# A change to a kernel

A Trainium2 kernel in raw Bass. Each change is traced through the code before it is run; then its result is given, and at the end why.

## The inputs

From the reference program:

~~~python
D_MODEL = 1024
BATCH = 1
SEQ = 512
DEPTH = 2
DEC_BATCH = 8
DEC_SEQ = 8
PAST_LEN = 2048
PAGE_SIZE = 128
N_A_LAYERS = DEPTH // 2
N_B_LAYERS = DEPTH - N_A_LAYERS
D_FF = 2816
EXPAND = 2
D_INNER = EXPAND * D_MODEL
SSM_HEAD_DIM = 64
SSM_HEADS = D_INNER // SSM_HEAD_DIM
SSM_GROUPS = 4
SSM_D_STATE = 128
CONV_WIDTH = 4
CONV_DIM = D_INNER + 2 * SSM_GROUPS * SSM_D_STATE
D_IN_PROJ = D_INNER + CONV_DIM + SSM_HEADS
SSD_CHUNK = 128
WINDOW = 128
ATT_HEAD_DIM = 64
N_Q_HEADS = D_MODEL // ATT_HEAD_DIM
N_KV_HEADS = 4
Q_PER_KV = N_Q_HEADS // N_KV_HEADS
NORM_EPS = 1e-5
kernel_name = 'hybrid_ssd_swa_yoco_step'
_drawn_inputs = setup_inputs
def setup_inputs(seed: int = 0) -> dict:
    key = jax.random.key(seed)
    ks = iter(jax.random.split(key, 32))
    f32 = jnp.float32
    def nrm(shape, scale):
        return jax.random.normal(next(ks), shape, f32) * scale
    def gain(shape):
        return 1.0 + 0.05 * jax.random.normal(next(ks), shape, f32)
    dt0 = jnp.exp(jax.random.uniform(next(ks), (N_A_LAYERS, SSM_HEADS), f32,
                                     math.log(1e-3), math.log(1e-1)))
    return {
        'x_prompt': nrm((BATCH, SEQ, D_MODEL), 1.0),
        'x_sample': nrm((DEC_BATCH, DEC_SEQ, D_MODEL), 1.0),
        'state_ssm': nrm((N_A_LAYERS, DEC_BATCH, SSM_HEADS, SSM_HEAD_DIM, SSM_D_STATE), 0.1),
        'state_conv': nrm((N_A_LAYERS, DEC_BATCH, CONV_WIDTH - 1, CONV_DIM), 1.0),
        'cache_k_win': nrm((DEC_BATCH, WINDOW, N_KV_HEADS, ATT_HEAD_DIM), 1.0),
        'cache_v_win': nrm((DEC_BATCH, WINDOW, N_KV_HEADS, ATT_HEAD_DIM), 1.0),
        'ffn1_norm': gain((DEPTH, D_MODEL)),
        'ffn1_w_gu': nrm((DEPTH, D_MODEL, 2 * D_FF), D_MODEL ** -0.5),
        'ffn1_w_down': nrm((DEPTH, D_FF, D_MODEL), D_FF ** -0.5),
        'mix_norm': gain((DEPTH, D_MODEL)),
        'ffn2_norm': gain((DEPTH, D_MODEL)),
        'ffn2_w_gu': nrm((DEPTH, D_MODEL, 2 * D_FF), D_MODEL ** -0.5),
        'ffn2_w_down': nrm((DEPTH, D_FF, D_MODEL), D_FF ** -0.5),
        'ssm_w_in': nrm((N_A_LAYERS, D_MODEL, D_IN_PROJ), D_MODEL ** -0.5),
        'ssm_conv_w': jax.random.uniform(next(ks), (N_A_LAYERS, CONV_WIDTH, CONV_DIM), f32, -0.5, 0.5),
        'ssm_conv_b': nrm((N_A_LAYERS, CONV_DIM), 0.02),
        'ssm_dt_bias': dt0 + jnp.log(-jnp.expm1(-dt0)),
        'ssm_a_log': jnp.log(jax.random.uniform(next(ks), (N_A_LAYERS, SSM_HEADS), f32, 1.0, 16.0)),
        'ssm_d': gain((N_A_LAYERS, SSM_HEADS)),
        'ssm_gate_norm': gain((N_A_LAYERS, D_INNER)),
        'ssm_w_out': nrm((N_A_LAYERS, D_INNER, D_MODEL), D_INNER ** -0.5),
        'kv_norm': gain((D_MODEL,)),
        'w_kv': nrm((D_MODEL, 2 * N_KV_HEADS * ATT_HEAD_DIM), D_MODEL ** -0.5),
        'attn_w_q': nrm((N_B_LAYERS, D_MODEL, N_Q_HEADS * ATT_HEAD_DIM), D_MODEL ** -0.5),
        'attn_sinks': nrm((N_B_LAYERS, N_Q_HEADS), 0.5),
        'attn_w_o': nrm((N_B_LAYERS, N_Q_HEADS * ATT_HEAD_DIM, D_MODEL), (N_Q_HEADS * ATT_HEAD_DIM) ** -0.5),
        'final_norm': gain((D_MODEL,)),
    }
def setup_inputs(seed=0):
    import zlib
    import numpy as np
    out = dict(_drawn_inputs(seed))
    spreads = {}
    factors = {'ffn2_norm': 2.807, 'attn_sinks': 3.584}
    for name, (base, spread) in spreads.items():
        noise = np.random.default_rng([zlib.crc32(name.encode()), seed]).standard_normal(out[name].shape)
        drawn = base * np.exp(spread * noise) if base else spread * noise
        out[name] = __import__('jax').numpy.asarray(drawn.astype(out[name].dtype))
    for name, factor in factors.items():
        out[name] = (out[name] * factor).astype(out[name].dtype)
    return out
~~~

## The kernel

This version passes the check below. Parts that the changes do not touch are left out, as marked.

~~~python
from contextlib import ExitStack
import numpy as np
import concourse.bass as bass
from concourse import mybir
F32 = mybir.dt.float32
F32R = mybir.dt.float32r
ALU = mybir.AluOpType
ACT = mybir.ActivationFunctionType
P = 128
D_MODEL, D_FF = 1024, 2816
SEQ, DEC_BATCH, DEC_SEQ = 512, 8, 8
S = DEC_BATCH * DEC_SEQ
T = SEQ + S
HALF = T // 2
NK = D_MODEL // P
NF = D_FF // P
D_INNER, HEADS, HEAD_DIM, GROUPS, D_STATE = 2048, 32, 64, 4, 128
CONV = 4
NX = D_INNER // P
NXBC = NX + 2 * GROUPS
L = 128
NC = SEQ // L
KVH, QH, HD, WINDOW = 4, 16, 64, 128
EPS = 1e-5
UNIT = 8
PAST = 2048
G_FFN1, G_MIX, G_FFN2, G_KV, G_FINAL = 0, 16, 32, 48, 56
G_GATE, G_D, G_CONVB, G_CONVW = 64, 80, 96, 120
NPARAM = G_CONVW + CONV * NXBC
C_ONES, C_IDENT, C_TRI, C_STRICT, C_TRI_S, C_STRICT_S, C_BLOCK = 0, 128, 256, 384, 512, 577, 641
NCONST = 649
KS = WINDOW + DEC_SEQ
# ... lines 33 to 40 left out
def unit_plan():
    plan, n = {}, 0
    for name, units in [("gu0", 2 * NF), ("down0", NK * 3), ("dt", 1), ("bc", 2 * GROUPS), ("xz", 2 * NX),
# ... lines 44 to 46 left out
        n += units
    plan["end"] = n
    return plan
# ... lines 50 to 56 stand in the diff
        m += tiles
    return plan
TILE = tile_plan()
XG = {"gu0": 0, "dt": 1, "gu1": 2, "kv": 3, "gu2": 4, "q": 5, "gu3": 6}
NORM = {"gu0": 0, "dt": 1, "gu1": 2, "kv": 3, "q": 4, "gu3": 5, "final": 6}
# ... lines 62 to 70 left out
def build(nc, w, x_in, params, consts, att_consts, dt_params, conv_state, ssm_state, ssm_state_t, cache_kt, cache_v,
          cache_kv, y_out, ssm_p_out, ssm_s_out, conv_p_out, conv_s_out, kwin_p_out, vwin_p_out, kv_kept_out,
          kv_new_out):
    with ExitStack() as ctx:
        sb = Map(nc, SBUF_BASE)
        x = sb("x", [P, NK, T])
        xhi = sb("xhi", [P, NK, T], F32R)
        xlo = sb("xlo", [P, NK, T], F32R)
        wraw = [sb(f"wraw{s}", [P, UNIT * P]) for s in range(2)]
# ... lines 80 to 84 left out
        sqsum = sb("sqsum", [P, T])
        sq = sb("sq", [P, T])
        arena = sb.at
        ffn = Map(nc, arena)
        hhi = ffn("hhi", [P, NF, T], F32R)
        hlo = ffn("hlo", [P, NF, T], F32R)
        gate = ffn("gate", [P, T])
# ... lines 92 to 97 stand in the diff
        Btm = mam("Btm", [P, GROUPS, NC + 1, P])
        cbm = mam("cbm", [P, GROUPS, T])
        Bm = mam("Bm", [S, DEC_BATCH, P])
        E = mam("E", [P, 2, ES])
# ... lines 102 to 114 left out
        gsum = mam("gsum", [P, GROUPS, T])
# ... lines 116 to 124 left out
        dts = [pre(f"dts{i}", [HEADS, T]) for i in range(5)]
        dtprm = pre("dtprm", [HEADS, 4])
        post = Map(nc, arena)
        ylo = post("ylo", [P, NX, T], F32R)
        yhi = post("yhi", [P, NX, T], F32R)
        ybuf = nc.alloc_sbuf_tensor_at("ybuf", [P, NK, T], F32, offset=arena)
        KVT = ffn("KVT", [P, 4, T])
# ... lines 132 to 135 left out
        VT = att("VT", [P, NC, KVH * HD])
# ... lines 137 to 146 left out
        PT = att("PT", [P, 2, 2 * NC - 1, P])
# ... lines 148 to 156 left out
        psum = ctx.enter_context(nc.psum_tensor("psum", [P, 8, 512], F32))
# ... lines 158 to 160 left out
        def sem(name):
            return ctx.enter_context(nc.semaphore(name))
        raw_loaded = [sem("raw_loaded0"), sem("raw_loaded1")]
        weights_hi = sem("weights_hi")
# ... lines 165 to 171 stand in the diff
        squared = sem("squared")
        sumsq = sem("sumsq")
# ... lines 174 to 177 left out
        silu_ready = sem("silu_ready")
# ... lines 179 to 213 left out
        y_step = sem("y_step")
# ... lines 215 to 218 left out
        gvar, gstd, grstd = sem("gvar"), sem("gstd"), sem("grstd")
        yn_ready, y_hi, y_lo = sem("yn_ready"), sem("y_hi"), sem("y_lo")
# ... lines 221 to 223 left out
        def halves(ap):
            return ap.rearrange("p (a n) -> p a n", a=2)
# ... lines 226 to 245 left out
        def column(at, c, stride=1):
            return prm[:, at + c * stride:at + c * stride + 1] if isinstance(c, int) else prm[:, bass.ds(c * stride + at, 1)]
        def acol(at, head):
            return attc[:, at + head:at + head + 1] if isinstance(head, int) else attc[:, bass.ds(head + at, 1)]
# ... lines 250 to 257 stand in the diff
                    sp.wait_ge(weights_lo, 2 * i + s + 1)
                    sp.dma_start(wraw[s][:], w[2 * i + 2 + s]).then_inc(raw_loaded[s], 16)
            for n in range(2 * pairs + 2, PLAN["end"]):
# ... lines 261 to 269 left out
        def _(pe):
            def unit(n, step, width, pair, hi, lo, k0, start, stop, k_wait=None, norm_after=None, used=None):
# ... lines 272 to 274 left out
                for k in range(width):
# ... lines 276 to 278 left out
                    for i, (wt, m) in enumerate(products):
                        for half in range(2):
                            last = pe.matmul(acc[:, 2 * pair + half, 0:HALF], wt[s][:, k * P:(k + 1) * P],
                                             m[:, k0 + k, half * HALF:(half + 1) * HALF],
                                             start=start and k == 0 and i == 0,
# ... lines 284 to 290 stand in the diff
                s = n % 2
                if part == 0:
                    pe.wait_ge(weights_lo, n + step + 1)
                for k in range(4 * part, 4 * part + 4):
                    for i, (wt, m) in enumerate(((whi, rhs[0]), (whi, rhs[1]), (wlo, rhs[0]))):
                        for half in range(2):
                            last = pe.matmul(acc[:, 2 * pair + half, 0:HALF], wt[s][:, k * P:(k + 1) * P],
                                             m[:, k, half * HALF:(half + 1) * HALF],
                                             start=k == 0 and i == 0, stop=k == NK - 1 and i == 2)
                if part == 1:
                    last.then_inc(units_done, 1)
# ... lines 302 to 309 left out
            def gate_up(ph, with_norm=True):
                n, m = PLAN[ph], TILE[ph]
                def body(i, first=False):
                    for u in range(2):
                        pe.wait_ge(evicted, m + 2 * i + u + 1)
                        unit(n + u, 2 * i, NK, (m + u) % 2, xhi, xlo, 0, True, True,
                             (xg_lo, NK * XG[ph]) if first and u == 0 else None,
                             norm_after=NORM[ph] if first and u == 0 and with_norm else None)
                body(0, True)
                with pe.Fori(1, NF) as i:
# ... lines 320 to 335 stand in the diff
                n, m = PLAN["kv"], TILE["kv"]
                for c in range(4):
                    pe.wait_ge(evicted, m + c + 1)
                    unit(n + c, 0, NK, (m + c) % 2, xhi, xlo, 0, True, True,
# ... lines 340 to 357 stand in the diff
                    for c in range(NC):
# ... lines 359 to 429 left out
            def heads():
                n, m = PLAN["xz"], TILE["xz"]
                def body(p, g, first=False, project=True, stats=None):
# ... lines 433 to 440 left out
                    if project:
                        pe.wait_ge(evicted, m + 2 * j + 3)
                        if stats is not None:
                            group_sum(stats, 0)
                            pe.wait_ge(gvar, stats + 1)
                        half_unit(n + 1, 2 * j, 0, 0)
                    turn_states(p)
# ... lines 448 to 456 stand in the diff
                half_unit(n + 1, 0, 0, 0)
                half_unit(n + 1, 0, 0, 1)
# ... lines 459 to 462 left out
                with pe.Fori(1, GROUPS - 1) as g:
                    with pe.Fori(0, 4) as q:
                        body(g * 4 + q, g)
                with pe.Fori(0, GROUPS - 1) as q:
# ... lines 467 to 480 stand in the diff
                for c in range(2):
# ... lines 482 to 485 left out
                for c in range(4):
                    last = pe.transpose(bank[7][0:S, c * P:(c + 1) * P], KVT[:, c, SEQ:T], ident)
# ... lines 488 to 522 left out
                def body(g, kp, first=False):
                    j = 2 * g + kp
                    pe.wait_ge(evicted, m + j + (1 if first else 2))
                    unit(n + kp, 2 * g, NK, 0, xhi, xlo, 0, True, True, (xg_lo, NK * XG["q"]) if first else None,
                         norm_after=NORM["q"] if first else None)
                    if first:
                        turn_keys_values()
                        pe.wait_ge(kv_kept, 3)
                    else:
                        turn_probs(j - 1)
                    scores(j, kp)
                    if not first:
                        weigh_values(j - 1, 1 - kp)
# ... lines 536 to 591 left out
        def _(act):
            act.dma_start(prm[:], params).then_inc(prm_loaded, 16)
            act.dma_start(cst[:], consts).then_inc(c_loaded, 16)
            def split_hi(n, step):
                act.wait_ge(raw_loaded[n % 2], 16 * (n // 2 + 1) + 8 * step)
                if n >= 2:
                    act.wait_ge(units_done, n + step - 1)
                act.activation(whi[n % 2][:], wraw[n % 2][:], ACT.Copy).then_inc(weights_hi, 1)
# ... lines 600 to 602 left out
            def std(e):
                act.wait_ge(var_ready, e + 1)
                act.activation(rstd[:], rstd[:], ACT.Sqrt).then_inc(std_ready, 1)
# ... lines 606 to 614 stand in the diff
                    split_hi(n + 3, 2 * i)
                    act.wait_ge(h_ready, NF * before + i + 1)
                    act.activation(hhi[:, i, :], hidden[:], ACT.Copy).then_inc(h_hi, 1)
# ... lines 618 to 620 left out
            def residual(ph, per, gain, last=False):
                n, m = PLAN[ph], TILE[ph]
                def body(i, splits=2 * per):
                    for d in range(2):
                        for a in range(per):
                            if per * d + a < splits:
                                split_hi(n + 2 + per * d + a, 2 * per * i)
                        if gain is not None:
                            act.wait_ge(evicted, m + 2 * i + d + 3)
                            gained(2 * i + d, gain)
                with act.Fori(0, NK // 2 - 1) as i:
                    body(i)
                body(NK // 2 - 1, 2 * per - 2 if last else 2 * per)
            def conv_act(c):
                act.wait_ge(conv_step, 4 * c + 4)
# ... lines 636 to 643 stand in the diff
                    if c:
# ... lines 645 to 650 left out
            def softplus(part):
# ... lines 652 to 658 stand in the diff
                    act.activation(e[:], e[:], ACT.Exp, scale=-1.0).then_inc(dt_act, 1)
# ... lines 660 to 684 left out
            def heads():
                n = PLAN["xz"]
                def z_act(j):
                    act.wait_ge(evicted, TILE["xz"] + 2 * j + 4)
                    act.wait_ge(conv_done, 2 * (j + 2 * GROUPS) + 2)
                    act.activation(th[:, 0:T], yall[:, j, :], ACT.Tanh).then_inc(z_tanh, 1)
                def body(p, first=False, project=True, stats=None):
                    j = p + 1
# ... lines 693 to 698 stand in the diff
                    if project:
                        act.wait_ge(z_ready, j)
# ... lines 701 to 708 stand in the diff
                split_hi(n + 3, 0)
# ... lines 710 to 716 left out
            def group_std(g):
                act.wait_ge(gvar, g + 1)
                act.activation(gsum[:, g, :], gsum[:, g, :], ACT.Sqrt).then_inc(gstd, 1)
# ... lines 720 to 736 stand in the diff
                    else:
                        act.wait_ge(units_done, n + 4)
                    gained(k, gain)
            def attention():
# ... lines 741 to 760 left out
                def out_hi(j):
                    act.wait_ge(pv_done, j + 1)
# ... lines 763 to 771 stand in the diff
                        act.activation(Kwin[:], bank[6][:, 0:2 * P], ACT.Copy).then_inc(kv_kept, 1)
                        act.activation(kvsam[:], bank[7][0:S, :], ACT.Copy).then_inc(kv_kept, 1)
# ... lines 774 to 797 left out
            def sample_attention():
# ... lines 799 to 805 left out
                for kp in range(2):
                    act.activation(ohi[:, kp:NK:2, SEQ:T].rearrange("p g (b t) -> p g b t", b=DEC_BATCH),
                                   bank[3][:, 256 * kp:256 * kp + 256].rearrange("p (b g t) -> p g b t", b=DEC_BATCH, g=4),
# ... lines 809 to 818 stand in the diff
# ... lines 819 to 832 left out
        def _(dve):
            dve.sem_inc(evicted, 2)
            def split_lo(n, step):
                dve.wait_ge(weights_hi, n + step + 1)
                dve.tensor_tensor(wlo[n % 2][:], wraw[n % 2][:], whi[n % 2][:].bitcast(F32),
                                  ALU.subtract).then_inc(weights_lo, 1)
# ... lines 839 to 843 left out
            def rms(e):
                dve.wait_ge(norm_sum, e + 1)
                dve.tensor_scalar(halves(rstd[:]), nrm[:, :, 0:HALF], 1.0 / D_MODEL, EPS, ALU.mult,
                                  ALU.add).then_inc(var_ready, 1)
                dve.wait_ge(std_ready, e + 1)
                dve.reciprocal(rstd[:], rstd[:]).then_inc(rstd_ready, 1)
                dve.wait_ge(rstd_ready, e + 1)
            def hidden_lo(before, i):
                dve.wait_ge(h_hi, NF * before + i + 1)
                dve.tensor_tensor(hlo[:, i, :], hidden[:], hhi[:, i, :].bitcast(F32),
                                  ALU.subtract).then_inc(h_lo, 1)
# ... lines 855 to 866 stand in the diff
                    dve.wait_ge(units_done, n + 2 * i + 2)
                    dve.tensor_tensor(halves(up[:]), out_of((m + 1) % 2), halves(rstd[:]), ALU.mult).then_inc(evicted, 1)
                    dve.wait_ge(silu_ready, NF * before + i + 1)
                    dve.wait_ge(evicted, m + 2 * i + 4)
                    dve.tensor_tensor(hidden[:], silu[:], up[:], ALU.mult).then_inc(h_ready, 1)
                body(0, True)
# ... lines 873 to 879 stand in the diff
                        for a in range(per):
                            if per * d + a < splits:
# ... lines 882 to 888 stand in the diff
                        else:
                            dve.scalar_tensor_tensor(tile, out_of((m + d) % 2), scale, tile, ALU.mult,
                                                     ALU.add).then_inc(evicted, 1)
# ... lines 892 to 899 left out
            def conv_in(c, ci, pair, last_inc=evicted):
                dve.wait_ge(conv_saved, 2 * ci)
                seqs = cbuf[:, 3 + SEQ:CBUF].rearrange("p (b r) -> p b r", b=DEC_BATCH)
                dve.tensor_copy(seqs[:, :, 0:3], cstate[:, c, :, :])
                dve.tensor_tensor(cbuf[:, 3:3 + HALF], acc[:, 2 * pair, 0:HALF], rstd[:, 0:HALF], ALU.mult)
                dve.tensor_tensor(cbuf[:, 3 + HALF:3 + SEQ], acc[:, 2 * pair + 1, 0:SEQ - HALF], rstd[:, HALF:SEQ],
                                  ALU.mult)
                dve.tensor_tensor(seqs[:, :, 3:3 + DEC_SEQ],
                                  acc[:, 2 * pair + 1, SEQ - HALF:HALF].rearrange("p (b t) -> p b t", b=DEC_BATCH),
                                  rstd[:, SEQ:T].rearrange("p (b t) -> p b t", b=DEC_BATCH), ALU.mult).then_inc(evicted, 1)
# ... lines 910 to 918 left out
            def conv_out(out, ci):
# ... lines 920 to 922 left out
                dve.scalar_tensor_tensor(out[:, SEQ:T].rearrange("p (b t) -> p b t", b=DEC_BATCH), seq_rows(th), 1.0,
# ... lines 924 to 933 stand in the diff
                        dve.wait_ge(st_loaded, 32)
# ... lines 935 to 953 stand in the diff
                    dve.wait_ge(dt_dve, 2)
                    dve.scalar_tensor_tensor(e[:], u[:], -1.0, e[:], ALU.add, ALU.subtract).then_inc(dt_dve, 1)
# ... lines 956 to 979 left out
            def heads():
# ... lines 981 to 987 stand in the diff
                    dt = dT[:, :, 0:HEADS].rearrange("p c (j h) -> p c j h", h=2)[:, :, p, :]
# ... lines 989 to 991 left out
                    dve.tensor_tensor(xdt[0:S, NC, :].rearrange("p (h d) -> p h d", h=2),
# ... lines 993 to 998 stand in the diff
# ... lines 999 to 1023 left out
                def z_out(j):
                    dve.wait_ge(units_done, n + 2 * j + 2)
                    dve.scalar_tensor_tensor(halves(yall[:, j, :]), out_of(0), 0.5, halves(rstd[:]), ALU.mult,
                                             ALU.mult).then_inc(evicted, 1)
                def z_gate(j):
# ... lines 1029 to 1037 stand in the diff
                        split_lo(n + 2, 2 * j)
                    if stats is not None:
# ... lines 1040 to 1051 left out
                    if project:
# ... lines 1053 to 1056 left out
                        split_lo(n + 3, 2 * j)
# ... lines 1058 to 1067 stand in the diff
                split_lo(n + 2, 0)
# ... lines 1069 to 1074 left out
                with dve.Fori(1, 4) as p:
                    body(p, 0)
# ... lines 1077 to 1116 stand in the diff
                n, m = PLAN["q"], TILE["q"]
                def softmax_in(g, kp):
# ... lines 1119 to 1142 left out
                def out_lo(j):
                    dve.wait_ge(o_hi, j + 1)
                    dve.tensor_tensor(olo[:, j, 0:SEQ], bank[6][:, :], ohi[:, j, 0:SEQ].bitcast(F32),
                                      ALU.subtract).then_inc(o_lo, 1)
# ... lines 1147 to 1153 stand in the diff
                        dve.wait_ge(scores_done, 2 * j)
# ... lines 1155 to 1162 stand in the diff
                        out_lo(j - 1)
# ... lines 1164 to 1189 left out
            def sample_attention():
                for kp in range(2):
                    dve.wait_ge(o_hi, NK + kp + 1)
                    dve.wait_ge(o_hi, NK + 2)
                    dve.tensor_tensor(olo[:, kp:NK:2, SEQ:T].rearrange("p g (b t) -> p g b t", b=DEC_BATCH),
                                      bank[3][:, 256 * kp:256 * kp + 256].rearrange("p (b g t) -> p g b t", b=DEC_BATCH, g=4),
                                      ohi[:, kp:NK:2, SEQ:T].bitcast(F32).rearrange("p g (b t) -> p g b t", b=DEC_BATCH),
                                      ALU.subtract).then_inc(o_lo, 1)
            dve.wait_ge(prm_loaded, 16)
# ... lines 1199 to 1207 stand in the diff
            heads()
# ... lines 1209 to 1223 left out
        @block.gpsimd
# ... lines 1225 to 1235 stand in the diff
                    pool.wait_ge(sumsq, NK * e + k)
                    pool.tensor_tensor(sq[:], x[:, k, :], x[:, k, :], ALU.mult).then_inc(squared, 1)
                    pool.wait_ge(squared, (NK - 1) * e + k)
                    pool.tensor_tensor(sqsum[:], sqsum[:], sq[:], ALU.add).then_inc(sumsq, 1)
# ... lines 1240 to 1263 left out
            def seg_operands(p):
# ... lines 1265 to 1269 left out
                pool.tensor_tensor(segLs[:], strict_s.unsqueeze(1).to_broadcast([S, 2, S]),
# ... lines 1271 to 1277 stand in the diff
                    pool.tensor_tensor(yd[:], xs[:], column(G_D, p).to_broadcast([P, T]), ALU.mult).then_inc(skip_ready, 1)
# ... lines 1279 to 1292 left out
                    if more:
                        pool.wait_ge(hs_stored, 16 * p + 16)
# ... lines 1295 to 1300 stand in the diff
                    pool.tensor_tensor(sq[:], yall[:, p, :], yall[:, p, :], ALU.mult).then_inc(ysq, 1)
# ... lines 1302 to 1316 left out
                with pool.Fori(1, GROUPS - 1) as g:
                    sequence_b(g)
# ... lines 1319 to 1327 stand in the diff
                pool.wait_ge(cnew_stored, 32)
                pool.wait_ge(hp_stored, 16 * NX)
# ... lines 1330 to 1336 left out
            def attention():
# ... lines 1338 to 1352 left out
                with pool.Fori(0, NK) as j:
                    scale(j)
                pool.wait_ge(new_stored, 16)
# ... lines 1356 to 1362 stand in the diff
            for c in range(2 * GROUPS):
# ... lines 1364 to 1383 left out
def units(w):
    K, M = w.shape
    kt = K // P
    kp = -(-kt // UNIT) * UNIT
    out = np.zeros((M // P, kp // UNIT, P, UNIT, P), w.dtype)
    v = w.reshape(kt, P, M // P, P).transpose(2, 1, 0, 3)
    for a in range(kp // UNIT):
        n = min(UNIT, kt - a * UNIT)
        out[:, a, :, :n] = v[:, :, a * UNIT:a * UNIT + n]
    return out.reshape(-1, P, UNIT * P)
# ... lines 1394 to 1400 left out
def kernel(**inputs):
    import concourse.bacc as bacc
    from concourse.bass_utils import run_bass_kernel_spmd
    I = {k: np.asarray(v) for k, v in inputs.items()}
    G = QH // KVH
    w_in = I["ssm_w_in"][0]
# ... lines 1407 to 1418 stand in the diff
    params = np.zeros((P, NPARAM), np.float32)
    for at, v in ((G_FFN1, I["ffn1_norm"]), (G_MIX, I["mix_norm"]), (G_FFN2, I["ffn2_norm"]), (G_KV, I["kv_norm"]),
# ... lines 1421 to 1478 left out
~~~

## The check

Each version is built for the chip and then run in the instruction-level simulator with its race detector on. The run must end, and the outputs must be finite and agree with the reference within bounds. A version can fail by a data race, a semaphore race, a deadlock, NaN or inf, wrong values, a read of memory that it has not written, or a refusal by the build. The simulator fills memory that was never written with NaN and refuses most reads of bytes that still belong to an earlier tile.

## Change 1, to the kernel above

~~~diff
--- before.py
+++ after.py
@@ -50,7 +50,7 @@
 PLAN = unit_plan()
 def tile_plan():
     plan, m = {}, 0
-    for name, tiles in [("gu0", 2 * NF), ("down0", NK), ("dt", 2), ("bc", 2 * GROUPS), ("xz", 2 * NX), ("out", NK),
+    for name, tiles in [("gu0", 2 * NF), ("down0", NK), ("dt", 1), ("bc", 2 * GROUPS + 1), ("xz", 2 * NX), ("out", NK),
                         ("gu1", 2 * NF), ("down1", NK), ("kv", 4), ("gu2", 2 * NF), ("down2", NK), ("q", NK),
                         ("o", NK), ("gu3", 2 * NF), ("down3", NK)]:
         plan[name] = m
@@ -92,6 +92,7 @@
         silu = ffn("silu", [P, T])
         up = ffn("up", [P, T])
         hidden = ffn("hidden", [P, T])
+        firstsq = nc.alloc_sbuf_tensor_at("firstsq", [P, NK - 1, T], F32, offset=arena + 4 * T * (NF - NK + 1))
         mam = Map(nc, arena)
         yall = mam("yall", [P, NX, T])
         CT = mam("CT", [P, GROUPS, T])
@@ -165,7 +166,8 @@
         weights_lo = sem("weights_lo")
         units_done = sem("units_done")
         evicted = sem("evicted")
-        x_loaded, prm_loaded, c_loaded = sem("x_loaded"), sem("prm_loaded"), sem("c_loaded")
+        x_loaded = [sem(f"x_loaded{k}") for k in range(NK)]
+        prm_loaded, c_loaded = sem("prm_loaded"), sem("c_loaded")
         xg_hi = sem("xg_hi")
         xg_used = sem("xg_used")
         xg_lo = sem("xg_lo")
@@ -250,8 +252,10 @@
         @block.sync
         def _(sp):
             sp.dma_start(wraw[0][:], w[0]).then_inc(raw_loaded[0], 16)
-            sp.dma_start(x[:], x_in).then_inc(x_loaded, 16)
-            sp.dma_start(wraw[1][:], w[1]).then_inc(raw_loaded[1], 16)
+            for k in range(NK):
+                sp.dma_start(x[:, k, :], x_in[:, k, :]).then_inc(x_loaded[k], 16)
+                if k == 1:
+                    sp.dma_start(wraw[1][:], w[1]).then_inc(raw_loaded[1], 16)
             pairs = (PLAN["end"] - 2) // 2
             with sp.Fori(0, pairs) as i:
                 for s in range(2):
@@ -284,7 +288,7 @@
                                              stop=stop and k == width - 1 and i == 2)
                     if used is not None and k < width - 1:
                         last.then_inc(used, 1)
-                    if norm_after is not None and k == 5:
+                    if norm_after is not None and k == 6:
                         norm(norm_after)
                 last.then_inc(units_done, 1)
             def half_unit(n, step, pair, part, rhs=(xhi, xlo)):
@@ -320,16 +324,21 @@
                     body(i)
             def residual(ph, widths, hi, lo, ready, before, kwise=False):
                 n, m, per = PLAN[ph], TILE[ph], len(widths)
-                def body(i, first=False):
+                def body(i):
                     for d in range(2):
                         pe.wait_ge(evicted, m + 2 * i + d + 1)
                         for a, width in enumerate(widths):
                             if not kwise:
                                 pe.wait_ge(ready, before + UNIT * a + width)
                             unit(n + per * d + a, 2 * per * i, width, (m + d) % 2, hi, lo, UNIT * a, a == 0,
-                                 a == per - 1, (ready, before + UNIT * a) if first and d == 0 and kwise else None)
+                                 a == per - 1)
                 if kwise:
-                    body(0, True)
+                    for a, width in enumerate(widths):
+                        for d in range(2):
+                            unit(n + 2 * a + d, 0, width, d, hi, lo, UNIT * a, a == 0, a == per - 1,
+                                 (ready, before + UNIT * a) if d == 0 else None)
+                            if a == d == 0:
+                                group_sum(GROUPS - 1, 6)
                 with pe.Fori(1 if kwise else 0, NK // 2) as i:
                     body(i)
             def key_value():
@@ -340,18 +349,18 @@
                          (xg_lo, NK * XG["kv"]) if c == 0 else None, norm_after=NORM["kv"] if c == 0 else None,
                          used=xg_used if c == 3 else None)
             def b_and_c():
-                pe.wait_ge(evicted, TILE["dt"] + 2)
-                unit(PLAN["dt"], 0, NK, 1, xhi, xlo, 0, True, True, (xg_lo, NK * XG["dt"]), norm_after=NORM["dt"])
+                pe.wait_ge(evicted, TILE["dt"] + 1)
+                unit(PLAN["dt"], 0, NK, 0, xhi, xlo, 0, True, True, (xg_lo, NK * XG["dt"]), norm_after=NORM["dt"])
                 for c in range(2 * GROUPS):
                     pe.wait_ge(evicted, TILE["bc"] + c + 1)
-                    unit(PLAN["bc"] + c, 0, NK, c % 2, xhi, xlo, 0, True, True)
+                    unit(PLAN["bc"] + c, 0, NK, (c + 1) % 2, xhi, xlo, 0, True, True)
             def b_c_products():
                 pe.wait_ge(rstd_ready, NORM["dt"] + 1)
                 for g in range(GROUPS):
                     b = 2 + 3 * (g % 2)
                     pe.wait_ge(conv_done, 2 * (GROUPS + g) + 2)
                     if g == 0:
-                        pe.wait_ge(evicted, TILE["xz"] + 2)
+                        pe.wait_ge(evicted, TILE["xz"] + 3)
                     if g >= 2:
                         pe.wait_ge(b_kept, 2 * g - 2)
                         pe.wait_ge(cb_kept, 2 * g - 2)
@@ -448,9 +457,9 @@
                     if project:
                         half_unit(n + 1, 2 * j, 0, 1)
                     outputs(p, g)
-                pe.wait_ge(evicted, m + 1)
-                half_unit(n, 0, 0, 0)
-                half_unit(n, 0, 0, 1)
+                pe.wait_ge(evicted, m)
+                half_unit(n, 0, 1, 0)
+                half_unit(n, 0, 1, 1)
                 b_c_products()
                 turn_dt()
                 pe.wait_ge(evicted, m + 3)
@@ -467,14 +476,14 @@
                     body(q + 12, GROUPS - 1, stats=q)
                 body(NX - 1, GROUPS - 1, project=False)
             def group_sum(g, b):
+                if b == 6:
+                    pe.wait_ge(y_step, 5 * NX)
                 pe.wait_ge(gsum_step, 4 * g + 4)
                 for half in range(2):
                     last = pe.matmul(psum[:, b + half, 0:HALF], cst[:, C_ONES:C_ONES + P],
                                      gsum[:, g, half * HALF:(half + 1) * HALF], start=True, stop=True)
                 last.then_inc(gnorm_sum, 1)
             def mixer_out():
-                pe.wait_ge(y_step, 5 * NX)
-                group_sum(GROUPS - 1, 6)
                 pe.wait_ge(evicted, TILE["out"] + 2)
                 residual("out", [NK, NK], yhi, ylo, y_lo, 0, kwise=True)
             def turn_keys_values():
@@ -606,9 +615,9 @@
             def gate_up(ph, before, with_norm=True):
                 n, m = PLAN[ph], TILE[ph]
                 def body(i, first=False):
-                    split_hi(n + 2, 2 * i)
                     if first and with_norm:
                         std(NORM[ph])
+                    split_hi(n + 2, 2 * i)
                     act.wait_ge(evicted, m + 2 * i + 3)
                     act.wait_ge(h_ready, NF * before + i)
                     act.activation(silu[:], gate[:], ACT.Silu).then_inc(silu_ready, 1)
@@ -636,8 +645,8 @@
                 act.activation(th[:, 0:CLEN], cacc[:, 0:CLEN], ACT.Tanh).then_inc(conv_tanh, 1)
             def b_and_c():
                 n = PLAN["bc"]
+                std(NORM["dt"])
                 split_hi(PLAN["dt"] + 2, 0)
-                std(NORM["dt"])
                 for c in range(2 * GROUPS):
                     split_hi(n + c + 2, 0)
                     act.wait_ge(evicted, TILE["bc"] + c + 3)
@@ -652,7 +661,7 @@
                 s1, e, u, ln, r = dts
                 if part == 0:
                     act.wait_ge(st_loaded, 32)
-                    act.wait_ge(evicted, TILE["dt"] + 4)
+                    act.wait_ge(evicted, TILE["dt"] + 3)
                     act.activation(e[:], s1[:], ACT.Abs, bias=dtprm[:, 0:1]).then_inc(dt_act, 1)
                     act.activation(dtprm[:, 2:3], dtprm[:, 1:2], ACT.Exp).then_inc(dt_act, 1)
                     act.wait_ge(dt_act, 1)
@@ -693,6 +702,8 @@
                     exponentials(p, first)
                     if project:
                         split_hi(n + 2, 2 * j)
+                    if stats is not None:
+                        group_std(stats)
                     act.wait_ge(h_turned, p + 1)
                     act.activation(hT[:], bank[5][:, 0:(NC - 1) * P].rearrange("p (c n) -> p c n", c=NC - 1),
                                    ACT.Copy).then_inc(hT_ready, 1)
@@ -701,8 +712,6 @@
                         conv_act(j + 2 * GROUPS)
                         split_hi(n + 3, 2 * j)
                         z_act(j)
-                    if stats is not None:
-                        group_std(stats)
                 split_hi(n + 2, 0)
                 keep_b()
                 conv_act(2 * GROUPS)
@@ -720,17 +729,16 @@
             def mixer_out(gain):
                 act.wait_ge(ssd_done, NX)
                 for p in range(NX):
-                    if p == 6:
+                    if p == 8:
                         group_std(GROUPS - 1)
                     act.wait_ge(yn_ready, p + 1)
-                    act.activation(yhi[:, p, :], yall[:, p, :], ACT.Copy).then_inc(y_hi, 1)
+                    act.activation(yhi[:, p, :], yall[:, p, :], ACT.Copy, scale=column(G_GATE, p)).then_inc(y_hi, 1)
                 residual("out", 2, gain)
             def key_value(gain):
                 n = PLAN["kv"]
+                std(NORM["kv"])
                 for c in range(4):
                     split_hi(n + c + 2, 0)
-                    if c == 0:
-                        std(NORM["kv"])
                 for k in range(NK):
                     if k < NK - 1:
                         act.wait_ge(xg_used, k + 1)
@@ -763,9 +771,10 @@
                     act.activation(ohi[:, j, 0:SEQ], bank[6][:, :], ACT.Copy).then_inc(o_hi, 1)
                 def body(g, kp, first=False):
                     j = 2 * g + kp
+                    if first:
+                        std(NORM["q"])
                     split_hi(n + 2 + kp, 2 * g)
                     if first:
-                        std(NORM["q"])
                         act.wait_ge(kv_turned, 1)
                         act.activation(VT[:].rearrange("p b v -> p (b v)").rearrange("p (a n) -> p a n", a=2), psum[:, 2:4, :],
                                        ACT.Copy).then_inc(kv_kept, 1)
@@ -809,10 +818,15 @@
                                    ACT.Copy).then_inc(o_hi, 1)
             act.wait_ge(prm_loaded, 16)
             split_hi(0, 0)
-            split_hi(1, 0)
-            act.wait_ge(x_loaded, 16)
             for k in range(NK):
+                act.wait_ge(x_loaded[k], 16)
                 gained(k, G_FFN1)
+                if k == 0:
+                    act.activation(sqsum[:], x[:, 0, :], ACT.Square).then_inc(sumsq, 1)
+                else:
+                    act.activation(firstsq[:, k - 1, :], x[:, k, :], ACT.Square).then_inc(squared, 1)
+                if k == 1:
+                    split_hi(1, 0)
             gate_up("gu0", 0)
             residual("down0", 3, G_MIX)
             b_and_c()
@@ -855,12 +869,16 @@
             def gate_up(ph, before, with_norm=True):
                 n, m = PLAN[ph], TILE[ph]
                 def body(i, first=False):
-                    split_lo(n + 2, 2 * i)
                     if first and with_norm:
                         rms(NORM[ph])
+                    else:
+                        split_lo(n + 2, 2 * i)
                     dve.wait_ge(units_done, n + 2 * i + 1)
-                    dve.wait_ge(silu_ready, NF * before + i)
+                    if before or not first:
+                        dve.wait_ge(silu_ready, NF * before + i)
                     dve.tensor_tensor(halves(gate[:]), out_of(m % 2), halves(rstd[:]), ALU.mult).then_inc(evicted, 1)
+                    if first and with_norm:
+                        split_lo(n + 2, 2 * i)
                     if not first:
                         hidden_lo(before, i - 1)
                     split_lo(n + 3, 2 * i)
@@ -873,7 +891,7 @@
                 with dve.Fori(1, NF) as i:
                     body(i)
                 hidden_lo(before, NF - 1)
-            def residual(ph, per, gain, q, scale=None, last=False):
+            def residual(ph, per, gain, q, scale=None, last=False, kwise=False):
                 n, m = PLAN[ph], TILE[ph]
                 def body(i, first=False, splits=2 * per):
                     for d in range(2):
@@ -882,7 +900,8 @@
                                 split_lo(n + 2 + per * d + a, 2 * per * i)
                             if a == 0 and not (first and d == 0) and gain is not None:
                                 gained_lo(2 * i + d - 1, gain, q)
-                        dve.wait_ge(units_done, n + 2 * per * i + per * d + per)
+                        dve.wait_ge(units_done, n + 2 * per - 1 + d if first and kwise
+                                    else n + 2 * per * i + per * d + per)
                         tile = halves(x[:, 2 * i + d, :])
                         if scale is None:
                             dve.tensor_tensor(tile, out_of((m + d) % 2), tile, ALU.add).then_inc(evicted, 1)
@@ -924,10 +943,9 @@
                                          seq_rows(cacc), ALU.add, ALU.mult).then_inc(conv_done, 1)
             def b_and_c():
                 n, m = PLAN["bc"], TILE["bc"]
-                dve.sem_inc(evicted, 1)
-                split_lo(PLAN["dt"] + 2, 0)
                 rms(NORM["dt"])
                 evict_dt()
+                split_lo(PLAN["dt"] + 2, 0)
                 for c in range(2 * GROUPS):
                     if c == 0:
                         split_lo(n + c + 2, 0)
@@ -935,19 +953,19 @@
                         dve.wait_ge(cleared, 5)
                         dve.wait_ge(conv_prm, 1)
                     dve.wait_ge(units_done, n + c + 1)
-                    conv_in(NX + c, c, c % 2)
+                    conv_in(NX + c, c, (c + 1) % 2)
                     conv_taps(NX + c, c, m + c, on_act=True)
                     conv_out(BT[:, c, :] if c < GROUPS else CT[:, c - GROUPS, :], c)
                     if c in (1, 3):
                         softplus(c // 2)
             def evict_dt():
                 dve.wait_ge(units_done, PLAN["dt"] + 1)
-                dve.tensor_tensor(halves(dts[0][:]), psum[0:HEADS, 2:4, 0:HALF],
+                dve.tensor_tensor(halves(dts[0][:]), psum[0:HEADS, 0:2, 0:HALF],
                                   halves(rstd[0:HEADS, :]), ALU.mult).then_inc(evicted, 1)
             def softplus(part):
                 s1, e, u, ln, r = dts
                 if part == 0:
-                    dve.wait_ge(evicted, TILE["dt"] + 4)
+                    dve.wait_ge(evicted, TILE["dt"] + 3)
                     dve.wait_ge(dt_act, 3)
                     dve.tensor_scalar(s1[:], s1[:], dtprm[:, 0:1], 0.0, ALU.add, ALU.max).then_inc(dt_dve, 1)
                     dve.tensor_scalar(u[:], e[:], 1.0, None, ALU.add).then_inc(dt_dve, 1)
@@ -981,7 +999,7 @@
                 n, m = PLAN["xz"], TILE["xz"]
                 def by_head(buf):
                     return buf.rearrange("p c (h d) -> p c h d", h=2)
-                def weighted(p, first):
+                def weighted(p, first, finish):
                     dve.wait_ge(x_turned, p + 1)
                     if not first:
                         dve.wait_ge(ssd_done, p)
@@ -993,6 +1011,8 @@
                                       bank[7][0:S, 0:P].rearrange("p (h d) -> p h d", h=2),
                                       dt[0:S, NC, :].unsqueeze(2).to_broadcast([S, 2, HEAD_DIM]),
                                       ALU.mult).then_inc(xdt_ready, 1)
+                    if finish is not None:
+                        group_rstd(finish)
                     dve.wait_ge(decay_ready, 5 * p + 3)
                     dve.wait_ge(xdt_ready, 2 * p + 2)
                     to_end = E[:, :, L - 1:SEQ:L].rearrange("p h c -> p c h")
@@ -1029,9 +1049,9 @@
                     dve.wait_ge(z_tanh, j + 1)
                     dve.scalar_tensor_tensor(yall[:, j, :], th[:, 0:T], 1.0, yall[:, j, :], ALU.add,
                                              ALU.mult).then_inc(z_ready, 1)
-                def body(p, g, first=False, project=True, stats=None):
+                def body(p, g, first=False, project=True, stats=None, finish=None):
                     j = p + 1
-                    weighted(p, first)
+                    weighted(p, first, finish)
                     if project:
                         dve.wait_ge(units_done, n + 2 * j + 1)
                         conv_in(j, j + 2 * GROUPS, 0)
@@ -1058,10 +1078,9 @@
                     gated(p)
                     if project:
                         z_gate(j)
-                    if stats is not None:
-                        group_norm(stats)
+                dve.sem_inc(evicted, 1)
                 dve.wait_ge(units_done, n + 1)
-                conv_in(0, 2 * GROUPS, 0)
+                conv_in(0, 2 * GROUPS, 1)
                 mask_cb()
                 conv_taps(0, 2 * GROUPS, m)
                 dve.wait_ge(weights_lo, n + 2)
@@ -1077,40 +1096,42 @@
                 with dve.Fori(1, GROUPS - 1) as g:
                     with dve.Fori(0, 4) as q:
                         body(g * 4 + q, g)
-                with dve.Fori(0, GROUPS - 1) as q:
-                    body(q + 12, GROUPS - 1, stats=q)
-                body(NX - 1, GROUPS - 1, project=False)
+                body(12, GROUPS - 1, stats=0)
+                with dve.Fori(1, GROUPS - 1) as q:
+                    body(q + 12, GROUPS - 1, stats=q, finish=q - 1)
+                body(NX - 1, GROUPS - 1, project=False, finish=GROUPS - 2)
             def group_var(g, b):
                 dve.wait_ge(gnorm_sum, g + 1)
                 dve.tensor_scalar(halves(gsum[:, g, :]), psum[:, b:b + 2, 0:HALF], float(GROUPS) / D_INNER, EPS,
                                   ALU.mult, ALU.add).then_inc(gvar, 1)
-            def group_norm(g):
+            def group_rstd(g):
                 dve.wait_ge(gstd, g + 1)
                 dve.reciprocal(gsum[:, g, :], gsum[:, g, :]).then_inc(grstd, 1)
+            def group_norm(g):
+                group_rstd(g)
                 dve.wait_ge(grstd, g + 1)
-                for i in range(4):
-                    p = g * 4 + i
-                    dve.scalar_tensor_tensor(yall[:, p, :], yall[:, p, :], column(G_GATE, p), gsum[:, g, :], ALU.mult,
-                                             ALU.mult).then_inc(yn_ready, 1)
+                dve.wait_ge(yn_ready, 4 * g)
+                for p in range(4 * g, 4 * g + 4):
+                    dve.tensor_tensor(yall[:, p, :], yall[:, p, :], gsum[:, g, :], ALU.mult).then_inc(yn_ready, 1)
             def mixer_out(gain, q):
                 for p in range(NX):
-                    if p == 4:
+                    if p == 7:
                         group_var(GROUPS - 1, 6)
                     if p == 8:
                         group_norm(GROUPS - 1)
                     low_part(p)
-                residual("out", 2, gain, q)
+                residual("out", 2, gain, q, kwise=True)
             def low_part(p):
                 dve.wait_ge(y_hi, p + 1)
-                dve.tensor_tensor(ylo[:, p, :], yall[:, p, :], yhi[:, p, :].bitcast(F32), ALU.subtract).then_inc(y_lo, 1)
+                dve.scalar_tensor_tensor(ylo[:, p, :], yall[:, p, :], column(G_GATE, p), yhi[:, p, :].bitcast(F32),
+                                         ALU.mult, ALU.subtract).then_inc(y_lo, 1)
             def key_value(gain, q):
                 n, m = PLAN["kv"], TILE["kv"]
+                rms(NORM["kv"])
                 for c in range(4):
-                    split_lo(n + c + 2, 0)
-                    if c == 0:
-                        rms(NORM["kv"])
                     dve.wait_ge(units_done, n + c + 1)
                     dve.tensor_tensor(halves(KVT[:, c, :]), out_of((m + c) % 2), halves(rstd[:]), ALU.mult).then_inc(evicted, 1)
+                    split_lo(n + c + 2, 0)
                 for k in range(NK):
                     gained_lo(k, gain, q)
             def attention():
@@ -1147,7 +1168,6 @@
                 def body(g, kp, first=False):
                     j = 2 * g + kp
                     if first:
-                        split_lo(n + 2 + kp, 2 * g)
                         rms(NORM["q"])
                     dve.wait_ge(units_done, n + j + 1)
                     if not first:
@@ -1155,8 +1175,7 @@
                         dve.wait_ge(qsam_ready, 2 * j)
                     dve.scalar_tensor_tensor(halves(qs[:]), out_of(0), HD ** -0.5, halves(rstd[:]), ALU.mult,
                                              ALU.mult).then_inc(evicted, 1)
-                    if not first:
-                        split_lo(n + 2 + kp, 2 * g)
+                    split_lo(n + 2 + kp, 2 * g)
                     softmax_in(g, kp)
                     denominators(j)
                     if not first:
@@ -1199,9 +1218,10 @@
             conv_params = prm[:, G_CONVB:NPARAM]
             dve.tensor_scalar(conv_params, conv_params, 0.5, None, ALU.mult).then_inc(conv_prm, 1)
             split_lo(0, 0)
-            split_lo(1, 0)
             for k in range(NK):
                 gained_lo(k, G_FFN1, 0)
+                if k == 1:
+                    split_lo(1, 0)
             gate_up("gu0", 0)
             residual("down0", 3, G_MIX, 1, 0.5)
             b_and_c()
@@ -1225,11 +1245,7 @@
         def _(pool):
             def squares(e, first_tile):
                 def body(k, first=False):
-                    if first_tile is None:
-                        if first:
-                            pool.wait_ge(x_loaded, 16)
-                    else:
-                        pool.wait_ge(evicted, first_tile + k + 3)
+                    pool.wait_ge(evicted, first_tile + k + 3)
                     if first:
                         pool.tensor_tensor(sqsum[:], x[:, 0, :], x[:, 0, :], ALU.mult).then_inc(sumsq, 1)
                         return
@@ -1271,7 +1287,7 @@
                                    dta[0:S, NC, :].unsqueeze(2).to_broadcast([S, 2, S]), ALU.mult).then_inc(seg_lhs, 1)
             def heads():
                 m = TILE["xz"]
-                def body(p, g, first=False, more=True):
+                def body(p, g, first=False, more=True, finish=None):
                     pool.wait_ge(conv_done, 2 * (2 * GROUPS + p) + 2)
                     if not first:
                         pool.wait_ge(y_step, 5 * p)
@@ -1295,6 +1311,11 @@
                         load_state(p + 1)
                         pool.wait_ge(ssd_done, p + 1)
                         load_state_t(p + 1)
+                    if finish is not None:
+                        pool.wait_ge(grstd, finish + 1)
+                        for i in range(4):
+                            pool.tensor_tensor(yall[:, finish * 4 + i, :], yall[:, finish * 4 + i, :],
+                                               gsum[:, finish, :], ALU.mult).then_inc(yn_ready, 1)
                     pool.wait_ge(y_step, 5 * p + 5)
                     if not first:
                         pool.wait_ge(gsum_step, p)
@@ -1319,9 +1340,10 @@
                     with pool.Fori(0, 4) as q:
                         body(g * 4 + q, g)
                 sequence_b(GROUPS - 1)
-                with pool.Fori(0, 3) as q:
-                    body(q + 12, GROUPS - 1)
-                body(NX - 1, GROUPS - 1, more=False)
+                body(12, GROUPS - 1)
+                with pool.Fori(1, GROUPS - 1) as q:
+                    body(q + 12, GROUPS - 1, finish=q - 1)
+                body(NX - 1, GROUPS - 1, more=False, finish=GROUPS - 2)
                 pool.wait_ge(conv_saved, 2 * NXBC)
                 pool.dma_start(conv_p_out, cnew[:]).then_inc(cnew_stored, 16)
                 pool.dma_start(conv_s_out, cstate[:]).then_inc(cnew_stored, 16)
@@ -1356,7 +1378,10 @@
                 pool.wait_ge(units_done, PLAN["o"])
                 pool.dma_start(Vnew[:], kv_new_out[:, KVH * HD:].rearrange("(b t) v -> t b v", b=DEC_BATCH)).then_inc(vnew_loaded, 16)
                 pool.wait_ge(win_stored, 32)
-            squares(0, None)
+            for k in range(1, NK):
+                pool.wait_ge(squared, k)
+                pool.wait_ge(sumsq, k)
+                pool.tensor_tensor(sqsum[:], sqsum[:], firstsq[:, k - 1, :], ALU.add).then_inc(sumsq, 1)
             squares(1, TILE["down0"])
             pool.dma_start(kv_kept_out, cache_kv[:, :, DEC_SEQ:WINDOW, :]).then_inc(cache_moved, 16)
             prepare_mixer()
@@ -1407,12 +1432,14 @@
     wz, wx, wbc = w_in[:, :D_INNER], w_in[:, D_INNER:2 * D_INNER], w_in[:, 2 * D_INNER:D_INNER + P * NXBC]
     wdt = np.zeros((D_MODEL, P), w_in.dtype)
     wdt[:, :HEADS] = w_in[:, D_INNER + P * NXBC:]
+    w_out = units(I["ssm_w_out"][0])
+    w_out[1:3] = w_out[2:0:-1].copy()
     by_tile = (KVH // 2, 2, G, HD)
     wq = I["attn_w_q"][0].reshape((D_MODEL,) + by_tile).transpose(0, 3, 1, 2, 4).reshape(D_MODEL, D_MODEL)
     wo = I["attn_w_o"][0].reshape(by_tile + (D_MODEL,)).transpose(2, 0, 1, 3, 4).reshape(D_MODEL, D_MODEL)
     weights = np.concatenate([
         gate_up_units(I["ffn1_w_gu"][0]), units(I["ffn1_w_down"][0]),
-        units(wdt), units(wbc), np.stack([units(wx), units(wz)], 1).reshape(-1, P, UNIT * P), units(I["ssm_w_out"][0]),
+        units(wdt), units(wbc), np.stack([units(wx), units(wz)], 1).reshape(-1, P, UNIT * P), w_out,
         gate_up_units(I["ffn2_w_gu"][0]), units(I["ffn2_w_down"][0]), units(I["w_kv"]),
         gate_up_units(I["ffn1_w_gu"][1]), units(I["ffn1_w_down"][1]), units(wq), units(wo),
         gate_up_units(I["ffn2_w_gu"][1]), units(I["ffn2_w_down"][1])])
~~~

### Trace

1. The hunks in order.
- `tile_plan`: "dt" 2→1 tiles, "bc" 8→9.
- New `firstsq` over the tail of `hhi`.
- `x_loaded` becomes eight semaphores, and SP loads `x` tile by tile.
- PE `unit`: the norm moves from k == 5 to 6.
- PE `residual`: the kwise first pair runs a-outer, d-inner, with `group_sum(GROUPS - 1, 6)` after the first unit.
- PE `b_and_c`, `b_c_products`, first xz half units: pairs and `evicted` counts change.
- `group_sum`/`mixer_out`: the `y_step` wait moves into `group_sum`, and the early call goes.
- ACT: `std` is placed before `split_hi` in gate_up, b_and_c, key_value and attention; softplus count; `group_std` moves inside `body`; mixer_out p == 6→8, gate gain as `scale`; opening squares on ACT.
- DVE: splits reordered; `residual` takes `kwise`; dt read from banks 0–1; `sem_inc` moved; `group_rstd` in `weighted`; `group_norm` loses its gain; mixer_out `group_var` at p == 7; `low_part` takes the gain; attention split moved.
- Pool: `squares(0, None)` replaced by adds of `firstsq`; `finish` multiplies of `yall`.
- Host: `w_out[1:3]` reversed.

2. Tile counts. TILE["down0"] = 44, dt = 52, bc = 53, xz = 62, so "xz" and everything after keep their numbers. With `dve.sem_inc(evicted, 2)`, tile t is evicted at `evicted` = t + 3. The dt unit is tile 52 in pair 0 and waits for 53, so tile 50, the last user of pair 0, is out. The eviction gives 55, and softplus on both engines waits `TILE["dt"] + 3` = 55. For bc, c = 0 is tile 53 in pair 1, waiting for 54 (tile 51). c = 7 is tile 60 in pair 0, waiting for 61 (tile 58). ACT waits 63 for c = 7, which is its eviction. Closed.

3. First xz units. `pe.wait_ge(evicted, m)` is 62, meaning tile 59 (c = 6, pair 1) is out; the half units go to pair 1. Then `sem_inc` makes 64 and `conv_in(0, 2 * GROUPS, 1)` makes 65. `b_c_products` starts at bank 2 for g = 0 and waits `TILE["xz"] + 3` = 65, so banks 2 and 3 have been read. Unit n + 1 uses pair 0 after `m + 3` = 65. Closed.

4. Opening sums. ACT writes `sqsum` from x[0] (`sumsq` 1) and `firstsq[k - 1]` (`squared` 1 to 7). Pool at k waits `squared` ≥ k and `sumsq` ≥ k, and ends at `sumsq` 8. `squares(1, …)` at k then waits 8 + k and 7 + k, as its unchanged formulas say. Is `firstsq` overwritten early? It covers `hhi` rows 15 to 21. ACT first writes `hhi[:, 0]` after `h_ready`, which follows `rstd` and the norm over the finished `sqsum`. Closed.

5. Moved splits at gate_up. Does PE need unit 2's weights before the norm? Unit 0 runs the norm at k == 6 and units 0 and 1 are already split, so `std`/`rms` need nothing from `split_hi(2)`. The same reasoning serves kv: DVE evicts c and then splits n + c + 2, while PE's next unit uses n + c + 1. The dropped `silu_ready` wait for before = 0 was a wait for 0. Closed.

6. Host order. Units from `units()` come as tile 0 a 0, tile 0 a 1, tile 1 a 0, tile 1 a 1. The assignment swaps places 1 and 2, giving a0d0, a0d1, a1d0, a1d1. PE uses `n + 2 * a + d`. DVE waits `n + 2 * per - 1 + d` = n + 3 for d = 0 (units n to n + 2) and n + 4 for d = 1. Closed.

7. Groups 0 to 2. At p = 13, `weighted` calls `group_rstd(0)`, needing `gstd` 1, which ACT gives in p = 12 after `gvar` 1. PE's body 12 runs `group_sum(0, 0)` and waits `gvar` 1. Pool at p = 13 waits `grstd` 1 and multiplies yall[0..3], giving `yn_ready` 4; after p = 15 it is 12. `group_norm(3)` waits `yn_ready` ≥ 12, so that semaphore's order is kept. Gain: `yhi` uses scale `column(G_GATE, p)`, and `low_part` computes yall·gain − yhi with the same column. Where DVE calls `group_var` for q lies in left-out lines. No fault appears here.

8. Group 3 across PE and DVE. In the PE kwise block the first unit is a = 0, d = 0:
`unit(n + 2 * a + d, 0, width, d, hi, lo, UNIT * a, a == 0, a == per - 1, (ready, before + UNIT * a) if d == 0 else None)`
Here width = NK = 8, hi = `yhi`, lo = `ylo`, ready = `y_lo`, before = 0. It reads `m[:, k0 + k, …]` for k = 0 to 7, so its last step reads `ylo[:, 7, :]`. Only after its last matmul comes `if a == d == 0: group_sum(GROUPS - 1, 6)`, the fourth increment of `gnorm_sum` (`stats` 0, 1, 2 made three).

9. DVE `mixer_out`, by hand. p = 0 to 6: `low_part(p)` waits `y_hi` p + 1 (`yn_ready` up to 12 allows it) and raises `y_lo` to 7. At p = 7, before `low_part(7)`, comes `group_var(GROUPS - 1, 6)`, whose first line is `dve.wait_ge(gnorm_sum, g + 1)`, a wait for 4. `y_lo` stands at 7.

10. Can PE reach 4 with `y_lo` at 7? The lines of `unit` that apply `k_wait` are left out. The pair `(ready, before + UNIT * a)` with a base of 0 must give a per-k threshold for the call to guard row k. Row 7 of `ylo` is written only by `low_part(7)`, the eighth increment. So PE at k = 7 waits for `y_lo` 8. DVE's program stands at `gnorm_sum` 4, ahead of the instruction that would make 8. PE's `group_sum` stands behind k = 7.

11. Is there another way out? The old kernel called `group_sum(GROUPS - 1, 6)` before `residual`, so a `group_var` at p == 4 was met without any unit. No other `gnorm_sum` increment is printed, and `group_sum` has one per call. ACT cannot help: it produces `y_hi` 8, then stops at p == 8 in `group_std(3)`, waiting for `gvar` 4, which is the blocked DVE instruction. The Trainium skill's architecture page says each engine has its own instruction stream and that engines synchronise only through semaphores; its PSUM page says the VectorE queue is strict FIFO. `low_part(7)` therefore cannot overtake the wait. If the hidden guard were one row looser, `ylo[7]` would be read before being written instead, but a guard of k + 1 is what the call implies.

12. Weighing. Steps 2 to 7 show no earlier fault in printed lines. The cycle in steps 8 to 11 is certain on every schedule: PE waits for `y_lo` 8, DVE for `gnorm_sum` 4, ACT for `gvar` 4. The forecast is a hang at the start of the mixer's output projection, one tile short: `group_var` stands before `low_part(7)`, while `group_sum` stands after the unit that needs it.

Verdict before the run: it deadlocks (chance of passing: 4 in 100).

### Result

The version deadlocked.

~~~text
DeadlockException: Deadlock detected!
simulate(): machine quiescent with 30 timeline(s) still parked — deadlock:
  core 0 I-2362: parked on SemWait { wait: SyncWait { sync_type: semaphore, id: 178, ant_name: Some("y_lo"), wait_mode: sem_ge_imm, wait_value: Some(8), wait_reg: None }, receive_overhead_ns: 29 }
  core 0 I-5710: parked on SemWait { wait: SyncWait { sync_type: semaphore, id: 173, ant_name: Some("gvar"), wait_mode: sem_ge_imm, wait_value: Some(4), wait_reg: None }, receive_overhead_ns: 8 }
[cut]
~~~

## Trying a fix

Steps 8 to 11 found this fault. The first printed line, `y_lo` at 8, is PE's wait at k == 7; the second, `gvar` at 4, is ACT's in `group_std(GROUPS - 1)`. The message is cut before DVE's `gnorm_sum` wait for 4. `group_var` must follow `low_part(7)`, the eighth `y_lo` increment.

~~~diff
--- before.py
+++ after.py
@@ -1116,7 +1116,6 @@
             def mixer_out(gain, q):
                 for p in range(NX):
-                    if p == 7:
+                    if p == 8:
                         group_var(GROUPS - 1, 6)
-                    if p == 8:
                         group_norm(GROUPS - 1)
                     low_part(p)
~~~

`low_part(7)` now raises `y_lo` to 8, so PE finishes its first unit and `group_sum` raises `gnorm_sum` to 4. `group_var` then gives `gvar` 4, ACT stands at its own p == 8 and gives `gstd` 4, and `group_norm` follows. No count changes, and no wait is dropped. The remaining risk is a later fault hidden by the hang, such as a race over `yall` or the reordered output units in lines left out; the printed counts show none. Chance of passing: 85 in 100.

The patched version passed the check.

The run ends with outputs in bounds, so the hang was the only fault that the check could find; the patched version was not run on a chip. The patch cures the cycle and adds no more order than PE's first unit already imposes: `group_var` now follows `low_part(7)`. It gives up only the place of `group_var` at p == 7. The other hunks were tested together, so none is proven alone.

## Why change 1 failed

The deciding rule is in the code: a wait whose only producer sits behind it in a cycle never ends. Before the change, `group_sum(GROUPS - 1, 6)` ran ahead of `residual` and needed no row of `ylo`, so the wait at `p == 4` was safe. A chip would likely hang too (not run): the Trainium skill's PSUM page makes the VectorE queue strict FIFO.

The trace in hindsight. Steps 8 to 11 decided it. Step 12 lists ACT in the cycle, but ACT has already given `y_hi` 8, so it only waits behind PE and DVE. The per-row guard in step 10 was inferred, because the lines of `unit` that apply `k_wait` are left out; the parked wait for 8 fits that guard and rules out the looser one of step 11, though the message names neither the engine nor `k`. Step 7 left the `group_var` calls for groups 0 to 2 open on left-out lines; the patched version's pass, with those hunks unchanged, shows no fault there in the simulator.

To carry over. When a matmul that produces a statistic is moved behind a unit that reads k rows, look at each in-order queue that writes any of those rows, or that gives what such a write waits for. On such a queue, a wait for that statistic, or for anything made from it, must stand after those instructions. As far as those rows go, a consumer on a queue that they do not need may wait anywhere.
